# Final half-slot expert: output assembly moved into PSUM accumulation, with a reworked evacuation and store of the four output blocks

A Trainium2 kernel in Tile, reviewed for correctness before it was run.

## The reference

~~~python
import math
import jax, jax.numpy as jnp
from jax import lax
import numpy as np
D_MODEL = 1024
BATCH = 1
SEQ = 256
DEPTH = 2
GRID_W = 64
CTX_LEN = 256
CHUNK = 128
Q_BLOCK = 128
NORM_EPS = 1e-6
ROPE_THETA = 10000.0
SSD_HEADS = 16
SSD_HEAD_DIM = 64
SSD_INNER = SSD_HEADS * SSD_HEAD_DIM
SSD_GROUPS = 2
SSD_STATE = 128
SSD_CONV = 3
SSD_CONV_CH = SSD_INNER + 2 * SSD_GROUPS * SSD_STATE
RET_HEADS = 4
RET_QK_DIM = 128
RET_V_DIM = 256
RET_QK = RET_HEADS * RET_QK_DIM
RET_INNER = RET_HEADS * RET_V_DIM
EVEN_IN = SSD_INNER + SSD_CONV_CH + 2 * SSD_HEADS + 2 * RET_QK + 2 * RET_INNER
EVEN_MIX = SSD_INNER + RET_INNER
DIFF_HEADS = 8
DIFF_HEAD_DIM = 64
DIFF_V_DIM = 2 * DIFF_HEAD_DIM
DIFF_INNER = DIFF_HEADS * DIFF_V_DIM
ODD_IN = 3 * DIFF_INNER
FFN_DENSE = 2816
N_EXPERTS = 8
TOP_K = 2
FFN_EXPERT = 3584
kernel_name = "hybrid_ssd_retention_diffattn_moe_dit"
def rms_norm(x, gain=None):
    xf = x.astype(jnp.float32)
    y = xf * lax.rsqrt(jnp.mean(xf * xf, axis=-1, keepdims=True) + NORM_EPS)
    if gain is not None:
        y = y * gain.astype(jnp.float32)
    return y.astype(x.dtype)
def adaln(cond, w, b):
    m = jax.nn.silu(cond) @ w + b
    return jnp.split(m[..., None, :], 6, axis=-1)
def modulate(x, gain, shift, scale):
    return rms_norm(x, gain) * (1 + scale) + shift
def rope_angles(pos, dim, theta):
    inv = theta ** (-jnp.arange(dim // 2, dtype=jnp.float32) / (dim // 2))
    return pos.astype(jnp.float32)[:, None] * inv[None, :]
def apply_rope(x, ang):
    half = x.shape[-1] // 2
    shape = (1, ang.shape[0]) + (1,) * (x.ndim - 3) + (half,)
    cos = jnp.cos(ang).reshape(shape).astype(x.dtype)
    sin = jnp.sin(ang).reshape(shape).astype(x.dtype)
    x1, x2 = x[..., :half], x[..., half:]
    return jnp.concatenate([x1 * cos - x2 * sin, x1 * sin + x2 * cos], axis=-1)
def rope_2d(x, ang_row, ang_col):
    half = x.shape[-1] // 2
    return jnp.concatenate([apply_rope(x[..., :half], ang_row), apply_rope(x[..., half:], ang_col)], axis=-1)
def dwconv_centred(x, w, b):
    K, C = w.shape
    y = lax.conv_general_dilated(x, w[:, None, :].astype(x.dtype), window_strides=(1,),
                                 padding=[(K // 2, K // 2)], dimension_numbers=('NWC', 'WIO', 'NWC'),
                                 feature_group_count=C)
    return y + b
def chunked_scan(q, k, v, log_a, h0):
    Bsz, L, G, N = q.shape
    R, P = v.shape[-2:]
    nc = L // CHUNK
    qc = q.reshape(Bsz, nc, CHUNK, G, N)
    kc = k.reshape(Bsz, nc, CHUNK, G, N)
    vc = v.reshape(Bsz, nc, CHUNK, G, R, P)
    a_cs = jnp.cumsum(log_a.astype(jnp.float32).reshape(Bsz, nc, CHUNK, G, R), axis=2)
    idx = jnp.arange(CHUNK)
    causal = (idx[:, None] >= idx[None, :])[:, :, None, None]
    diff = a_cs[:, :, :, None] - a_cs[:, :, None, :]
    decay = jnp.exp(jnp.where(causal, diff, -jnp.inf))
    scores = jnp.einsum('bclgn,bcsgn->bclsg', qc, kc)
    y_diag = jnp.einsum('bclsgr,bcsgrp->bclgrp', scores[..., None] * decay, vc)
    to_end = jnp.exp(a_cs[:, :, -1:] - a_cs)
    states = jnp.einsum('bcsgn,bcsgrp->bcgrpn', kc, vc * to_end[..., None])
    a_tot = jnp.exp(a_cs[:, :, -1])
    def step(h, inp):
        s_c, g_c = inp
        return h * g_c[..., None, None] + s_c, h
    h_fin, h_in = lax.scan(step, h0.astype(jnp.float32), (jnp.moveaxis(states, 1, 0), jnp.moveaxis(a_tot, 1, 0)))
    h_in = jnp.moveaxis(h_in, 0, 1)
    y_off = jnp.einsum('bclgn,bcgrpn->bclgrp', qc, h_in) * jnp.exp(a_cs)[..., None]
    y = (y_diag + y_off).reshape(Bsz, L, G, R, P)
    return y.astype(v.dtype), h_fin
def bidir_scan(q, k, v_f, v_b, la_f, la_b, h0_f, h0_b):
    y_f, h_f = chunked_scan(q, k, v_f, la_f, h0_f)
    flip = lambda t: jnp.flip(t, axis=1)
    y_b, h_b = chunked_scan(flip(q), flip(k), flip(v_b), flip(la_b), h0_b)
    return y_f + flip(y_b), h_f, h_b
def even_prepare(h, ang, w_in, conv_w, conv_b, dt_bias, a_log, ret_decay):
    Bsz, L, _ = h.shape
    G, R = SSD_GROUPS, SSD_HEADS // SSD_GROUPS
    cuts = np.cumsum([SSD_INNER, SSD_CONV_CH, 2 * SSD_HEADS, RET_QK, RET_QK, RET_INNER]).tolist()
    z, xbc, dt, rq, rk, rv, rg = jnp.split(h @ w_in, cuts, axis=-1)
    xbc = jax.nn.silu(dwconv_centred(xbc, conv_w, conv_b))
    xs, bm, cm = jnp.split(xbc, [SSD_INNER, SSD_INNER + SSD_GROUPS * SSD_STATE], axis=-1)
    xs = xs.reshape(Bsz, L, G, R, SSD_HEAD_DIM)
    bm = bm.reshape(Bsz, L, G, SSD_STATE)
    cm = cm.reshape(Bsz, L, G, SSD_STATE)
    dt = jax.nn.softplus((dt.reshape(Bsz, L, 2, SSD_HEADS) + dt_bias).astype(jnp.float32))
    log_a = (dt * -jnp.exp(a_log.astype(jnp.float32))).reshape(Bsz, L, 2, G, R)
    xdt = xs[:, :, None] * dt.reshape(Bsz, L, 2, G, R, 1).astype(xs.dtype)
    ssd = (cm, bm, xdt[:, :, 0], xdt[:, :, 1], log_a[:, :, 0], log_a[:, :, 1])
    rq = apply_rope(rq.reshape(Bsz, L, RET_HEADS, RET_QK_DIM), ang)
    rk = apply_rope(rk.reshape(Bsz, L, RET_HEADS, RET_QK_DIM), ang) * (RET_QK_DIM ** -0.5)
    rv = rv.reshape(Bsz, L, RET_HEADS, 1, RET_V_DIM)
    rla = jnp.broadcast_to(-jnp.exp(ret_decay.astype(jnp.float32))[:, None, None, :, None],
                           (2, Bsz, L, RET_HEADS, 1))
    ret = (rq, rk, rv, rv, rla[0], rla[1])
    return ssd, ret, xs, z, rg
def even_finish(ssd_y, ret_y, xs, z, rg, d_skip, ssd_norm, w_out):
    Bsz, L = z.shape[:2]
    y = ssd_y + xs * d_skip.reshape(SSD_GROUPS, -1, 1)
    y = rms_norm(y.reshape(Bsz, L, SSD_INNER) * jax.nn.silu(z), ssd_norm)
    r = rms_norm(ret_y.reshape(Bsz, L, RET_HEADS, RET_V_DIM)).reshape(Bsz, L, RET_INNER) * jax.nn.silu(rg)
    return jnp.concatenate([y, r], axis=-1) @ w_out
def odd_qkv(h, w_in, q_norm, k_norm, ang_row=None, ang_col=None):
    Bsz, L, _ = h.shape
    q, k, v = jnp.split(h @ w_in, 3, axis=-1)
    q = rms_norm(q.reshape(Bsz, L, DIFF_HEADS, 2, DIFF_HEAD_DIM), q_norm)
    k = rms_norm(k.reshape(Bsz, L, DIFF_HEADS, 2, DIFF_HEAD_DIM), k_norm)
    if ang_row is not None:
        q = rope_2d(q, ang_row, ang_col)
        k = rope_2d(k, ang_row, ang_col)
    return q * (DIFF_HEAD_DIM ** -0.5), k, v.reshape(Bsz, L, DIFF_HEADS, DIFF_V_DIM)
def diff_attend(q, k, v, lam):
    s = jnp.einsum('bqhmd,bkhmd->bhmqk', q, k).astype(jnp.float32)
    p = jax.nn.softmax(s, axis=-1)
    a = p[:, :, 0] - lam.astype(jnp.float32) * p[:, :, 1]
    return jnp.einsum('bhqk,bkhe->bqhe', a.astype(v.dtype), v)
def diff_out(o, lam_init, subln, w_out):
    Bsz, L = o.shape[:2]
    o = rms_norm(o, subln) * (1.0 - lam_init)
    return o.reshape(Bsz, L, DIFF_INNER) @ w_out
def swiglu(h, w_gate, w_up, w_down):
    return (jax.nn.silu(h @ w_gate) * (h @ w_up)) @ w_down
def moe(h, w_router, w_gate, w_up, w_down):
    logits = (h @ w_router).astype(jnp.float32)
    top_val, top_idx = lax.top_k(logits, TOP_K)
    top_w = jax.nn.softmax(top_val, axis=-1)
    combine = jnp.sum(jax.nn.one_hot(top_idx, N_EXPERTS, dtype=jnp.float32) * top_w[..., None], axis=-2)
    out = jnp.zeros_like(h)
    for e in range(N_EXPERTS):
        out = out + combine[..., e:e + 1].astype(h.dtype) * swiglu(h, w_gate[e], w_up[e], w_down[e])
    return out
def setup_inputs(seed: int = 0) -> dict:
    key = jax.random.key(seed)
    ks = iter(jax.random.split(key, 64))
    f32 = jnp.float32
    D = D_MODEL
    ne, no = (DEPTH + 1) // 2, DEPTH // 2
    def nrm(shape, scale):
        return jax.random.normal(next(ks), shape, f32) * scale
    def gain(shape):
        return 1.0 + nrm(shape, 0.01)
    x = nrm((BATCH, SEQ, D), 1.0)
    c = nrm((BATCH, D), 1.0)
    ctx = nrm((BATCH, CTX_LEN, D), 1.0)
    c_ctx = nrm((D,), 1.0)
    u = jax.random.uniform(next(ks), (ne, 2, SSD_HEADS), f32)
    dt0 = jnp.exp(u * (math.log(0.1) - math.log(0.001)) + math.log(0.001))
    gam = 1.0 - 2.0 ** (-5.0 - jnp.arange(RET_HEADS, dtype=f32))
    return {
        "x": x, "c": c, "ctx": ctx, "c_ctx": c_ctx,
        "even_w_mod": nrm((ne, D, 6 * D), 0.5 * D ** -0.5),
        "even_b_mod": nrm((ne, 6 * D), 0.01),
        "even_norm1": gain((ne, D)),
        "even_norm2": gain((ne, D)),
        "even_w_in": nrm((ne, D, EVEN_IN), D ** -0.5),
        "even_conv_w": nrm((ne, SSD_CONV, SSD_CONV_CH), SSD_CONV ** -0.5),
        "even_conv_b": nrm((ne, SSD_CONV_CH), 0.01),
        "even_dt_bias": dt0 + jnp.log(-jnp.expm1(-dt0)),
        "even_a_log": jnp.log(jax.random.uniform(next(ks), (ne, 2, SSD_HEADS), f32, 1.0, 16.0)),
        "even_d": gain((ne, SSD_HEADS)),
        "even_ssd_norm": gain((ne, SSD_INNER)),
        "even_ret_decay": jnp.log(-jnp.log(gam)) + nrm((ne, 2, RET_HEADS), 0.05),
        "even_w_out": nrm((ne, EVEN_MIX, D), EVEN_MIX ** -0.5),
        "even_ffn_gate": nrm((ne, D, FFN_DENSE), D ** -0.5),
        "even_ffn_up": nrm((ne, D, FFN_DENSE), D ** -0.5),
        "even_ffn_down": nrm((ne, FFN_DENSE, D), FFN_DENSE ** -0.5),
        "odd_w_mod": nrm((no, D, 6 * D), 0.5 * D ** -0.5),
        "odd_b_mod": nrm((no, 6 * D), 0.01),
        "odd_norm1": gain((no, D)),
        "odd_norm2": gain((no, D)),
        "odd_w_in": nrm((no, D, ODD_IN), D ** -0.5),
        "odd_q_norm": gain((no, DIFF_HEAD_DIM)),
        "odd_k_norm": gain((no, DIFF_HEAD_DIM)),
        "odd_lambda": nrm((no, 4, DIFF_HEAD_DIM), 0.1),
        "odd_subln": gain((no, DIFF_V_DIM)),
        "odd_w_out": nrm((no, DIFF_INNER, D), DIFF_INNER ** -0.5),
        "odd_router": nrm((no, D, N_EXPERTS), D ** -0.5),
        "odd_exp_gate": nrm((no, N_EXPERTS, D, FFN_EXPERT), D ** -0.5),
        "odd_exp_up": nrm((no, N_EXPERTS, D, FFN_EXPERT), D ** -0.5),
        "odd_exp_down": nrm((no, N_EXPERTS, FFN_EXPERT, D), FFN_EXPERT ** -0.5),
    }
def reference(x, c, ctx, c_ctx, even_w_mod, even_b_mod, even_norm1, even_norm2, even_w_in, even_conv_w,
              even_conv_b, even_dt_bias, even_a_log, even_d, even_ssd_norm, even_ret_decay, even_w_out,
              even_ffn_gate, even_ffn_up, even_ffn_down, odd_w_mod, odd_b_mod, odd_norm1, odd_norm2, odd_w_in,
              odd_q_norm, odd_k_norm, odd_lambda, odd_subln, odd_w_out, odd_router, odd_exp_gate, odd_exp_up,
              odd_exp_down):
    Bsz, L, _ = x.shape
    Lc = ctx.shape[1]
    n_rows = L // GRID_W
    row = jnp.broadcast_to(jnp.arange(n_rows)[:, None], (n_rows, GRID_W)).reshape(-1)
    col = jnp.broadcast_to(jnp.arange(GRID_W)[None, :], (n_rows, GRID_W)).reshape(-1)
    ang_row = rope_angles(row, DIFF_HEAD_DIM // 2, ROPE_THETA)
    ang_col = rope_angles(col, DIFF_HEAD_DIM // 2, ROPE_THETA)
    ang_ret_ctx = rope_angles(jnp.arange(Lc), RET_QK_DIM, ROPE_THETA)
    ang_ret_lat = rope_angles(Lc + jnp.arange(L), RET_QK_DIM, ROPE_THETA)
    zeros_ssd = jnp.zeros((Bsz, SSD_GROUPS, SSD_HEADS // SSD_GROUPS, SSD_HEAD_DIM, SSD_STATE), jnp.float32)
    zeros_ret = jnp.zeros((Bsz, RET_HEADS, 1, RET_V_DIM, RET_QK_DIM), jnp.float32)
    xl, xc = x, ctx
    for i in range(DEPTH):
        j = i // 2
        last = i == DEPTH - 1
        if i % 2 == 0:
            sh1, sc1, g1, sh2, sc2, g2 = adaln(c, even_w_mod[j], even_b_mod[j])
            csh1, csc1, cg1, csh2, csc2, cg2 = adaln(c_ctx, even_w_mod[j], even_b_mod[j])
            hl = modulate(xl, even_norm1[j], sh1, sc1)
            hc = modulate(xc, even_norm1[j], csh1, csc1)
            p_args = (even_w_in[j], even_conv_w[j], even_conv_b[j], even_dt_bias[j], even_a_log[j], even_ret_decay[j])
            ssd_c, ret_c, xs_c, z_c, rg_c = even_prepare(hc, ang_ret_ctx, *p_args)
            ssd_l, ret_l, xs_l, z_l, rg_l = even_prepare(hl, ang_ret_lat, *p_args)
            ys_c, hs_f, hs_b = bidir_scan(*ssd_c, zeros_ssd, zeros_ssd)
            yr_c, hr_f, hr_b = bidir_scan(*ret_c, zeros_ret, zeros_ret)
            ys_l, _, _ = bidir_scan(*ssd_l, hs_f, hs_b)
            yr_l, _, _ = bidir_scan(*ret_l, hr_f, hr_b)
            xl = xl + g1 * even_finish(ys_l, yr_l, xs_l, z_l, rg_l, even_d[j], even_ssd_norm[j], even_w_out[j])
            hl = modulate(xl, even_norm2[j], sh2, sc2)
            xl = xl + g2 * swiglu(hl, even_ffn_gate[j], even_ffn_up[j], even_ffn_down[j])
            if not last:
                xc = xc + cg1 * even_finish(ys_c, yr_c, xs_c, z_c, rg_c, even_d[j], even_ssd_norm[j], even_w_out[j])
                hc = modulate(xc, even_norm2[j], csh2, csc2)
                xc = xc + cg2 * swiglu(hc, even_ffn_gate[j], even_ffn_up[j], even_ffn_down[j])
        else:
            sh1, sc1, g1, sh2, sc2, g2 = adaln(c, odd_w_mod[j], odd_b_mod[j])
            csh1, csc1, cg1, csh2, csc2, cg2 = adaln(c_ctx, odd_w_mod[j], odd_b_mod[j])
            hl = modulate(xl, odd_norm1[j], sh1, sc1)
            hc = modulate(xc, odd_norm1[j], csh1, csc1)
            lam_init = 0.8 - 0.6 * math.exp(-0.3 * i)
            lq1, lk1, lq2, lk2 = odd_lambda[j]
            lam = jnp.exp(jnp.sum(lq1 * lk1)) - jnp.exp(jnp.sum(lq2 * lk2)) + lam_init
            q_c, k_c, v_c = odd_qkv(hc, odd_w_in[j], odd_q_norm[j], odd_k_norm[j])
            q_l, k_l, v_l = odd_qkv(hl, odd_w_in[j], odd_q_norm[j], odd_k_norm[j], ang_row, ang_col)
            k_all = jnp.concatenate([k_c, k_l], axis=1)
            v_all = jnp.concatenate([v_c, v_l], axis=1)
            nb = L // Q_BLOCK
            qb = jnp.moveaxis(q_l.reshape(Bsz, nb, Q_BLOCK, DIFF_HEADS, 2, DIFF_HEAD_DIM), 1, 0)
            ob = lax.map(lambda q_blk: diff_attend(q_blk, k_all, v_all, lam), qb)
            o_l = jnp.moveaxis(ob, 0, 1).reshape(Bsz, L, DIFF_HEADS, DIFF_V_DIM)
            xl = xl + g1 * diff_out(o_l, lam_init, odd_subln[j], odd_w_out[j])
            hl = modulate(xl, odd_norm2[j], sh2, sc2)
            xl = xl + g2 * moe(hl, odd_router[j], odd_exp_gate[j], odd_exp_up[j], odd_exp_down[j])
            if not last:
                o_c = diff_attend(q_c, k_c, v_c, lam)
                xc = xc + cg1 * diff_out(o_c, lam_init, odd_subln[j], odd_w_out[j])
                hc = modulate(xc, odd_norm2[j], csh2, csc2)
                xc = xc + cg2 * moe(hc, odd_router[j], odd_exp_gate[j], odd_exp_up[j], odd_exp_down[j])
    return xl
_drawn_inputs = setup_inputs
def setup_inputs(seed=0):
    import zlib
    import numpy as np
    out = dict(_drawn_inputs(seed))
    spreads = {}
    factors = {'even_b_mod': 3.524,
     'even_norm1': 7.446,
     'even_norm2': 8.0,
     'even_conv_b': 8.0,
     'even_d': 200.0,
     'even_ssd_norm': 21.546,
     'odd_b_mod': 3.641,
     'odd_norm1': 30.439,
     'odd_norm2': 21.547,
     'odd_q_norm': 29.17,
     'odd_k_norm': 33.19,
     'odd_lambda': 2.768,
     'odd_subln': 64.0}
    for name, (base, spread) in spreads.items():
        noise = np.random.default_rng([zlib.crc32(name.encode()), seed]).standard_normal(out[name].shape)
        drawn = base * np.exp(spread * noise) if base else spread * noise
        out[name] = __import__('jax').numpy.asarray(drawn.astype(out[name].dtype))
    for name, factor in factors.items():
        out[name] = (out[name] * factor).astype(out[name].dtype)
    return out
~~~

## The kernel before

This version passed the check below.

Parts that the change does not touch are left out, as marked.

~~~python
import math
from contextlib import ExitStack
import numpy as np
import concourse.bass as bass
import concourse.tile as tile
from concourse import mybir
from concourse._compat import with_exitstack
F32 = mybir.dt.float32
F32R = mybir.dt.float32r
BF16 = mybir.dt.bfloat16
I32 = mybir.dt.int32
AF = mybir.ActivationFunctionType
ALU = mybir.AluOpType
AX = mybir.AxisListType
PSUM = bass.MemoryType.PSUM
P = 128
D = 1024
KD = D // P
TT = 4
EPS = 1e-6
FFN = 2816
NE = 8
CAP = P
HALF = 64
ORDER = (0, 7, 1, 6, 2, 5, 3, 4)
SLOTS = (CAP,) * 4 + (HALF,) * 4
FE = 3584
LAM_INIT = 0.8 - 0.6 * math.exp(-0.3)
C_ID, C_LE, C_GE, C_ONE, C_IO, C_FOLD, C_TIE = 0, 128, 256, 384, 512, 640, 672
Z_RF, Z_RB, Z_L1, Z_LB, Z_COS, Z_SIN, Z_CS = 0, 128, 256, 384, 512, 768, 1024
O_C, O_S, O_N = 0, 128, 256
ONE = ("q8", "msb", "m0", "m1", "s1", "s2", "s5")
# ... lines 33 to 118 left out
class Net:
    def __init__(self, ctx, tc, a, out):
        self.tc, self.nc, self.a, self.out = tc, tc.nc, a, out
        pool = lambda n, b=1, **k: ctx.enter_context(tc.tile_pool(name=n, bufs=b, **k))
# ... lines 123 to 128 left out
    def big(self, slot, shape=(P, 4096), dt=F32, name=None):
        return self.pb.tile(list(shape), dt, name=name or f"big{slot}", tag=f"big{slot}")
    def scr(self, tag, shape=(P, 512), dt=F32, bufs=None):
        bufs = bufs or (1 if tag in ONE else 2)
        return self.ps.tile(list(shape), dt, name=tag, tag=tag, bufs=bufs)
    def mm(self, i):
        return self.pp.tile([P, 512], F32, name=f"mm{i}", tag=f"mm{i}", bufs=1)
    def acc(self):
        return self.pp.tile([P, 512], F32, name="acc", tag="acc", bufs=2)
    def tr(self):
        return self.pp.tile([P, 512], F32, name="tr", tag="tr", bufs=2)
# ... lines 140 to 142 left out
    def wraw(self, ap):
        t = self.pw.tile([P, 1024], F32, name="raw", tag="raw", bufs=5)
        self.nc.sync.dma_start(t, ap)
        return t
    def wsplit(self, raw):
        nc = self.nc
        hi = self.pw.tile([P, 1024], F32R, name="hi", tag="hi", bufs=3)
        lo = self.pw.tile([P, 1024], F32R, name="lo", tag="lo", bufs=3)
# ... lines 151 to 153 left out
    def halves(self, ap):
        for u in range(ap.shape[0]):
            yield u, self.wraw(ap[u])
    def mm3(self, ps, lh, ll, rh, rl, first, last, skip=False):
        mm = self.nc.tensor.matmul
        mm(ps, lh, rh, start=first, stop=False, skip_group_check=skip)
        mm(ps, lh, rl, start=False, stop=False, skip_group_check=skip)
        mm(ps, ll, rh, start=False, stop=last, skip_group_check=skip)
    def tok_block(self, ap, h, evac, toks=range(TT), bank0=0, lead=0, tail=0):
        ps = {}
        nu = ap.shape[0]
        def part(u, w, ts):
            for kk in range(2):
                hh, hl = h(2 * u + kk)
                c = slice(512 * kk, 512 * kk + 512)
                for t in ts:
                    if t not in ps:
                        ps[t] = self.mm(bank0 + list(toks).index(t))
                    s = slice(P * t, P * t + P)
                    self.mm3(ps[t], hh[:, s], hl[:, s], w[0][:, c], w[1][:, c], u + kk == 0, u == nu - 1 and kk == 1)
# ... lines 174 to 187 left out
    def feat_block(self, ap, h, evac, lead=0):
        ps = {}
        nu = ap.shape[0]
        def part(u, w, s):
            for kk in range(2):
                hh, hl = h(2 * u + kk)
                for f in range(4):
                    if f not in ps:
                        ps[f] = self.mm(f)
                    c = slice(512 * kk + P * f, 512 * kk + P * f + P)
                    self.mm3(ps[f][:, s], w[0][:, c], w[1][:, c], hh[:, s], hl[:, s],
# ... lines 199 to 240 left out
    def adaln(self, layer, chunks, room=iter(())):
        nc = self.nc
        for j in chunks:
# ... lines 244 to 246 left out
            if big is not None:
                for u in range(2):
                    nc.sync.dma_start(big[:, 4 * u:4 * u + 4, :].rearrange("p (u k) c -> p u (k c)", u=2),
                                      wm[2 * u:2 * u + 2].rearrange("u p c -> p u c"))
                pieces = ((u, big[:, 2 * u:2 * u + 2, :].rearrange("p k c -> p (k c)")) for u in range(4))
# ... lines 252 to 264 left out
            for f in range(4):
                nc.tensor.transpose(pt[:, P * f:P * f + P], ms[:, P * f:P * f + P], self.ident)
            self.mod_put(layer, j, pt.rearrange("p (s f g r) -> p s f r g", s=2, f=2, g=4)[:, :, :, 0:2, :], 2)
    def adaln_v(self, layer, chunks):
        nc = self.nc
        for j in chunks:
            n = 2 if j < 4 else 1
            sums = [self.scr(f"s{i + 1}") for i in range(n)]
            for u, raw in self.halves(self.a[layer + "_wmod"][j]):
                for kk in range(2):
                    k = 2 * u + kk
                    w = raw[:, 512 * kk:512 * kk + 512]
                    for i, t in enumerate(sums):
                        if k == 0:
                            nc.vector.tensor_scalar(t, w, self.cond[:, k, i:i + 1], None, op0=ALU.mult)
                        else:
                            nc.vector.scalar_tensor_tensor(t, w, self.cond[:, k, i:i + 1], t, op0=ALU.mult, op1=ALU.add)
                yield
            for i, t in enumerate(sums):
                pt = self.tr()
                for f in range(4):
                    nc.tensor.transpose(pt[:, P * f:P * f + P], t[:, P * f:P * f + P], self.ident)
                self.mod_put(layer, j, pt.rearrange("p (s f r k) -> p s f r k", s=2, f=2, r=1), 1, i)
    def row(self, layer, part, which, out):
        nc = self.nc
        mod = self.mods[layer][0]
        for j in range(2):
            pt = self.tr()
            for f in range(4):
                k = KD * part + 4 * j + f
                nc.tensor.transpose(pt[:, P * f:P * f + P], mod[:, k, which:which + 1].to_broadcast([P, P]), self.ident)
            nc.scalar.activation(out[:, 512 * j:512 * j + 512], pt, AF.Copy)
    def gates(self, layer, part, n=2):
# ... lines 298 to 300 left out
    def norm_rows(self, xs, outs):
# ... lines 302 to 305 left out
        rs = self.scr("nrs", (P, 4))
        for t, x in enumerate(xs):
            nc.scalar.activation(junk, x, AF.Square, accum_out=ss[:, t:t + 1])
        self.rstd(rs[:, 0:n], ss[:, 0:n], n, 1.0 / D)
        for t, (x, o) in enumerate(zip(xs, outs)):
            if t % 2 == 0:
                nc.vector.tensor_scalar(o, x, rs[:, t:t + 1], None, op0=ALU.mult)
            else:
                nc.scalar.activation(o, x, AF.Copy, scale=rs[:, t:t + 1])
    def modulated(self, layer, part, x, norm, hh, hl, xn):
        nc = self.nc
        v = nc.vector
        A = self.pc.tile([P, KD, 2], F32, name="Acol", tag="Acol", bufs=2)
# ... lines 319 to 321 left out
        def cols(k, i):
# ... lines 323 to 328 left out
            for kk in range(2):
                for t in range(2):
                    nc.tensor.transpose(pt[:, kk, P * t:P * t + P], xn[:, 2 * i + t, P * (k + kk):P * (k + kk) + P],
                                        self.ident)
            hf = self.scr("s4", (P, 2, 256))
            s = slice(256 * i, 256 * i + 256)
# ... lines 335 to 340 left out
    def load_const(self, name, tag=None):
        t = self.pc.tile(list(self.a[name].shape), F32, name=name, tag=tag or name)
        self.nc.sync.dma_start(t, self.a[name])
        return t
    def start(self):
# ... lines 346 to 348 left out
        for t in range(TT):
            nc.sync.dma_start(self.x[:, t, :], self.a["xin"][t])
        self.cond = self.pc.tile([P, KD, 32], F32, name="cond32")
        nc.vector.memset(self.cond, 0.0)
# ... lines 353 to 356 left out
        self.con = self.load_const("con")
        self.ident = self.con[:, C_ID:C_ID + P]
        self.mods = {n: (self.pc.tile([P, 48, 2], F32, name=n + "_mod"), self.load_const(n + "_bmod"))
                     for n in ("even", "odd")}
# ... lines 361 to 393 left out
class Layer0(Net):
    def consts0(self):
# ... lines 396 to 399 left out
        self.small = self.pc.tile([P, 88], F32, name="small")
        nc.sync.dma_start(self.small, self.rep("small", 0, 88))
        gl = self.scr("m0", (P, 256))
        nc.sync.dma_start(gl, a["gl"])
        self.gl = self.pc.tile([P, 256], F32R, name="gl")
        nc.scalar.activation(self.gl, gl, AF.Copy)
        self.wdt = self.scr("s1", (P, 256))
        nc.sync.dma_start(self.wdt, a["w_dt"])
        self.zer = self.load_const("zer")
        b5 = self.big(5, name="b5")
# ... lines 410 to 415 left out
    def layer0(self):
# ... lines 417 to 441 left out
        self.zg = self.pd.tile([2, 2, TT, P, 512], F32, name="zg")
# ... lines 443 to 454 left out
        for t in range(TT):
            nc.sync.dma_start(self.x[:, t, :], a["xin"][t])
        hy = lambda k: (yh[:, k, :], yl[:, k, :])
        uo = lambda j, lo, hi: a["w_out"][j, lo:hi]
# ... lines 459 to 508 left out
    def spill(self, i, j):
        nc = self.nc
        def f(t, ps):
            u = self.scr("s4", bufs=2)
            nc.scalar.activation(u, ps, AF.Copy)
            nc.sync.dma_start(self.zg[i, j, t], u)
        return f
    def gated(self, i, y):
        nc = self.nc
        for t in range(TT):
            for j in range(2):
                u = self.scr("s3")
                nc.sync.dma_start(u, self.zg[i, j, t])
                nc.scalar.activation(u, u, AF.Silu)
                w = y[:, t, 512 * j:512 * j + 512]
# ... lines 524 to 541 left out
    def split_T(self, xt, hh, hl, gain):
        nc = self.nc
        for k in range(KD):
            pt = self.tr()
            for t in range(TT):
                nc.tensor.transpose(pt[:, P * t:P * t + P], xt(t)[:, P * k:P * k + P], self.ident)
            if gain is None:
                nc.scalar.activation(hh[:, k, :], pt, AF.Copy)
# ... lines 550 to 555 left out
    def conv(self, f0, ps):
# ... lines 557 to 559 left out
        for f in range(4):
# ... lines 561 to 575 left out
            if 2 <= j < 4:
                continue
            pt = self.tr()
            for c in range(TT):
                nc.tensor.transpose(pt[:, P * c:P * c + P], dst[:, P * c:P * c + P], self.ident)
            to = self.bm[:, :, P * j:P * j + P] if j < 2 else self.xs[:, :, P * (j - 4):P * (j - 4) + P]
            nc.scalar.activation(to, pt.rearrange("p (c f) -> p c f", c=TT), AF.Copy)
    def dt_part(self, h):
# ... lines 584 to 592 left out
        for k in range(KD):
            for i, m in enumerate(h(k)):
                nc.tensor.matmul(pd, w2[:, k].rearrange("p a b c -> p (a b c)"), m,
                                 start=k + i == 0, stop=k + i == KD)
# ... lines 597 to 599 left out
        for t in range(TT):
            nc.tensor.matmul(ps[:, 32 * t:32 * t + 32], dT[0:64, P * t:P * t + P],
                             self.con[0:64, C_FOLD:C_FOLD + 32], start=True, stop=True)
        N = TT * 32
        n3 = lambda ap: ap.rearrange("p (t c) -> p t c", c=32)
        bc = lambda lo: self.small[:, None, lo:lo + 32].to_broadcast([P, TT, 32])
        new = lambda n, dt=F32: pc.tile([P, N], dt, name=n)
# ... lines 607 to 620 left out
        ea = pc.tile([P, 32], F32, name="ea")
# ... lines 622 to 632 left out
        half = lambda ap, d: n3(ap)[:, :, 16 * d:16 * d + 16]
        for i, (m0, m1) in enumerate(((le, ge), (gt, lt), (one, one))):
            for dr, m in enumerate((m0, m1)):
                o = pa[:, N * i:N * i + N]
                nc.tensor.matmul(half(o, dr), m, half(la, dr), start=True, stop=True)
        self.ex = pc.tile([P, 3 * N], F32, name="dt_ex")
        nc.scalar.activation(self.ex, pa[:, 0:3 * N], AF.Exp)
# ... lines 640 to 642 left out
    def ssd(self):
# ... lines 644 to 652 left out
        for g in range(2):
# ... lines 654 to 656 left out
            for n in range(3):
                for d in range(2):
# ... lines 659 to 661 left out
                    pt = self.tr()
                    nc.tensor.matmul(pt, self.bm[:, c, P * g:P * g + P], vt, start=True, stop=True)
                    new = hin[d][:, n, :]
                    if n:
# ... lines 666 to 672 left out
            for c in range(TT):
                cs = slice(P * c, P * c + P)
                pt = self.tr()
                nc.tensor.matmul(pt[:, 0:P], self.bT[:, g, cs], self.cT[:, g, cs], start=True, stop=True)
                sc = self.scr("ssc", (P, 2, P))
                v.tensor_tensor(sc[:, 0], pt[:, 0:P], le, op=ALU.mult)
# ... lines 679 to 681 left out
                for q in range(2):
                    pe = self.tr()
                    rr = self.scr("q8", (P, 4, 4, P), F32R)
                    four = lambda ap, d: hs(ap, c, d, g)[:, 4 * q:4 * q + 4]
                    for d, (m, tri) in enumerate(((gt, le), (lt, ge))):
                        for i, lx in enumerate((self.la_h, self.la_l)):
                            r = rr[:, 2 * d + i]
                            col = four(lx.bitcast(F32), d)
# ... lines 690 to 705 left out
                    for j in range(4):
                        o = slice(64 * (4 * q + j), 64 * (4 * q + j) + 64)
                        nc.tensor.matmul(py[:, o], w[:, j], xc[:, o], start=q + j == 0, stop=q + j == 4,
                                         skip_group_check=True)
                v.tensor_tensor(hd(xc), hd(xc), wide(self.small[:, 64 + 8 * g:72 + 8 * g]), op=ALU.mult)
                v.tensor_tensor(xc, xc, py, op=ALU.add)
                for d in range(2):
                    if c not in before[d]:
                        continue
                    po = self.tr()
                    nc.tensor.matmul(po, self.cT[:, g, cs], before[d][c], start=True, stop=True)
                    t = self.scr("s0")
                    v.tensor_tensor(hd(t), hd(po), wide(hs(self.eacs, c, d, g)), op=ALU.mult)
# ... lines 719 to 742 left out
    def heads_T(self, t, o, dst):
        nc = self.nc
        pt = self.tr()
        for h in range(4):
            nc.tensor.transpose(pt[:, P * h:P * h + P], o[:, P * h:P * h + P], self.ident)
        nc.scalar.activation(dst[:, :, P * t:P * t + P], pt.rearrange("p (h t) -> p h t", h=4), AF.Copy)
    def retention(self):
# ... lines 750 to 753 left out
        lam = pc.tile([P, 8], F32, name="rlam")
        nc.scalar.activation(lam, self.small[:, 80:88], AF.Exp)
        v.tensor_scalar(lam, lam, -1.0, None, op0=ALU.mult)
        tot = pc.tile([P, 8], F32, name="rtot")
        nc.scalar.activation(tot, lam, AF.Exp, scale=float(P))
        kf = pc.tile([P, 8], F32, name="rkf")
# ... lines 760 to 765 left out
        for hp in range(2):
# ... lines 767 to 770 left out
            for j in range(2):
                h = 2 * hp + j
                e = self.scr("m0")
                for d, (lo, m) in enumerate(((Z_RF, C_LE), (Z_RB, C_GE))):
                    nc.scalar.activation(e[:, P * d:P * d + P], z(lo), AF.Exp, scale=lam[:, 4 * d + h:4 * d + h + 1])
                    v.tensor_tensor(e[:, P * d:P * d + P], e[:, P * d:P * d + P], self.con[:, m:m + P], op=ALU.mult)
# ... lines 777 to 788 left out
            for n in range(3):
                for d in range(2):
# ... lines 791 to 797 left out
                    for j in range(2):
                        nc.tensor.matmul(pt[:, 256 * j:256 * j + 256], kt[:, P * j:P * j + P],
                                         self.rv[:, c, 512 * hp + 256 * j:512 * hp + 256 * j + 256],
                                         start=True, stop=True)
                    new = hin[d][:, n, :]
                    if n:
# ... lines 804 to 811 left out
            for c in range(TT):
                cs = slice(P * c, P * c + P)
                pt = self.tr()
                for j in range(2):
                    nc.tensor.matmul(pt[:, P * j:P * j + P], self.kT[:, 2 * hp + j, cs], self.qT[:, 2 * hp + j, cs],
                                     start=True, stop=True)
                m = self.scr("m1", (P, 2, P))
                v.tensor_tensor(m, two(pt[:, 0:256]), dec, op=ALU.mult)
                py = self.acc()
                for j in range(2):
                    w = slice(256 * j, 256 * j + 256)
                    prod = [(m[:, j], self.rv[:, c, 512 * hp + 256 * j:512 * hp + 256 * j + 256])]
                    prod += [(qs[j, d][:, cs], before[d][c][:, w]) for d in range(2) if c in before[d]]
                    for i, (l, r) in enumerate(prod):
                        nc.tensor.matmul(py[:, w], l, r, start=i == 0, stop=i == len(prod) - 1)
                junk = self.scr("s5", (P, D), BF16)
# ... lines 828 to 835 left out
class Layer1(Layer0):
    def layer1(self):
# ... lines 838 to 840 left out
        odd = self.scr("m0", (P, O_N))
        nc.sync.dma_start(odd, a["odd"])
        gn = self.scr("m1", (P, 256))
        nc.sync.dma_start(gn, self.rep("qkn", 0, 256))
        knc = self.load_const("knc")
        sub = self.load_const("subln")
        self.tabs = self.pc.tile([P, 4, 128], F32, name="tabs", tag="zer")
# ... lines 848 to 854 left out
        lt = self.scr("s1", (P, 256))
        nc.sync.dma_start(lt, self.rep("lam", 0, 256))
        l4 = lt.rearrange("p (a b c) -> p a b c", a=2, b=2)
        lp = self.scr("s2", (P, 2, 64))
        v.tensor_tensor(lp, l4[:, :, 0], l4[:, :, 1], op=ALU.mult)
        l2 = self.pc.tile([P, 2], F32, name="lam2")
        v.tensor_reduce(l2, lp, axis=AX.X, op=ALU.add)
        nc.scalar.activation(l2, l2, AF.Exp)
        self.lam = self.pc.tile([P, 1], F32, name="lam1")
# ... lines 864 to 901 left out
        self.o_ss, self.o_eps = (self.pc.tile([P, 2, 2, 4], F32, name=n) for n in ("o_ss", "o_eps"))
# ... lines 903 to 907 left out
        self.attended(1)
        ps = [self.mm(i) for i in range(4)]
        add = [self.add_x(j) for j in range(2)]
        for group in ([(u, j)] for u, j in ((0, 0), (0, 1), (1, 0), (1, 1), (2, 0))), [[(2, 1), (3, 0), (3, 1)]]:
# ... lines 912 to 926 left out
    def attended(self, i):
# ... lines 928 to 936 left out
        for k in range(4 * i, 4 * i + 4, 2):
            pt = self.tr()
            for kk in range(2):
                for t in range(2):
                    c = 256 * kk + P * t
                    nc.tensor.transpose(pt[:, c:c + P], self.o[:, t, P * (k + kk):P * (k + kk) + P], self.ident)
            p3 = pt.rearrange("p (k s) -> p k s", k=2)
            k2 = slice(k, k + 2)
# ... lines 945 to 970 left out
    def put_T(self, n, dst, scale):
        nc = self.nc
        pt = self.tr()
        for h in range(4):
            nc.tensor.transpose(pt[:, P * h:P * h + P], n[:, P * h:P * h + P], self.ident)
        p3 = pt.rearrange("p (h t) -> p h t", h=4)
        if scale is None:
# ... lines 978 to 980 left out
    def attention(self, heads):
        nc = self.nc
        v = nc.vector
        for h in heads:
            for t in range(2):
# ... lines 986 to 988 left out
                for m in range(2):
                    r = slice(64 * m, 64 * m + 64)
                    ps = self.mm(2 * t + m)
                    nc.tensor.matmul(ps, self.qT1[r, h, qs], self.kT1[r, h, :], start=True, stop=True)
                    v.tensor_reduce(st[:, m:m + 1], ps, axis=AX.X, op=ALU.max, negate=True)
                    e = self.scr(f"s{3 * m}")
                    nc.scalar.activation(e, ps, AF.Exp, bias=st[:, m:m + 1], accum_out=st[:, 2 + m:3 + m])
# ... lines 996 to 1002 left out
                for c in range(4):
                    nc.tensor.transpose(pt[:, P * c:P * c + P], p[0][:, P * c:P * c + P], self.ident)
                at = self.scr(f"s{1 + t}")
                nc.scalar.activation(at, pt, AF.Copy)
# ... lines 1007 to 1013 left out
class Layer1Experts(Layer1):
    def experts_room(self):
        nc = self.nc
        v = nc.vector
        self.moe = self.x[:, 0:2, :]
        wr = self.load_const("router", "dt_u").rearrange("p (k e) -> p k e", e=NE)
        n2 = self.load_const("odd_n2", "even_n2")
# ... lines 1021 to 1025 left out
        new = lambda n, shape, tag=None: self.pc.tile([P] + shape, F32, name=n, tag=tag or n)
# ... lines 1027 to 1035 left out
    def choose(self, t):
# ... lines 1037 to 1044 left out
        for i in range(2):
            pt = self.tr()
            for k in range(4):
                nc.tensor.transpose(pt[:, P * k:P * k + P], x[:, 512 * i + P * k:512 * i + P * k + P], self.ident)
            nc.scalar.activation(xT[i], pt, AF.Copy)
        for k in range(KD):
# ... lines 1051 to 1067 left out
        if t:
            nc.tensor.matmul(pr[:, 0:NE], one, self.sel[:, 0, :], start=True, stop=False)
        nc.tensor.matmul(pr[:, 0:NE], le, sel, start=not t, stop=True)
        self.ranked = v.tensor_tensor(self.rank[:, t, :], pr[:, 0:NE], sel, op=ALU.mult)
        yield
        m = self.scr("rmx", (P, 4))
        v.tensor_reduce(m[:, 0:1], lg, axis=AX.X, op=ALU.max, negate=True)
        nc.scalar.activation(ex, lg, AF.Exp, bias=m[:, 0:1])
        v.tensor_tensor(ex, ex, sel, op=ALU.mult)
# ... lines 1077 to 1079 left out
    def experts(self):
# ... lines 1081 to 1085 left out
        self.sorted()
        for i, n in enumerate(ORDER):
            if n:
                self.eid[n] = nc.values_load(self.ids[0:1, n:n + 1], engines=[mybir.EngineType.SP],
# ... lines 1090 to 1094 left out
        with self.tc.If(more > 0):
            self.nraw, self.wide, self.al_slot, self.rooms = 0, (3, 0, 1), 2, {}
            for t in range(2):
                v.memset(self.moe[:, t, :], 0.0)
            for n in range(NE):
                extra = nc.values_load(self.extra[0:1, n:n + 1], min_val=-P, max_val=256)
                with self.tc.If(extra > 0):
                    self.expert(n, self.gather(n, SLOTS[n]), SLOTS[n], None, False, False)
            for t in range(2):
                for j in range(2):
                    c = slice(512 * j, 512 * j + 512)
                    u = self.scr("s3")
                    v.tensor_tensor(u, self.moe[:, t, c], self.rest[:, 2, c], op=ALU.mult)
                    self.put(t, c, u)
    def sorted(self):
        nc = self.nc
        v = nc.vector
        room = self.pc.tile([P, 384], F32, name="order", tag="dt_ex")
# ... lines 1113 to 1137 left out
        self.place, self.wts = (new([2, NE]) for _ in range(2))
        num = new([2, NE])
        u = self.scr("s3", (P, 2, NE, NE))
        for src, dst in ((self.rank, self.place), (self.cw, self.wts)):
            v.tensor_tensor(u, src[:, :, None, :].to_broadcast([P, 2, NE, NE]),
                            hot[:, None].to_broadcast([P, 2, NE, NE]), op=ALU.mult)
            v.tensor_reduce(dst, u, axis=AX.X, op=ALU.add)
        v.tensor_tensor(u[:, 0], e8(io), hot, op=ALU.mult)
        v.tensor_tensor(u[:, 1], e8(cnt), hot, op=ALU.mult)
        v.tensor_reduce(num, u, axis=AX.X, op=ALU.add)
        v.tensor_scalar(num[:, 0], num[:, 0], -1.0, None, op0=ALU.add)
        self.ids = new([NE]).bitcast(I32)
        v.tensor_copy(self.ids, num[:, 0])
        for lo, hi, cap in ((0, 4, CAP), (4, NE, HALF)):
            v.tensor_scalar(num[:, 1, lo:hi], num[:, 1, lo:hi], -float(cap), None, op0=ALU.add)
        self.extra = new([NE]).bitcast(I32)
        v.tensor_copy(self.extra, num[:, 1])
        top = new([1])
        v.tensor_reduce(top, num[:, 1], axis=AX.X, op=ALU.max)
        v.tensor_scalar(top, top, 0.0, None, op0=ALU.max)
        self.more = new([1]).bitcast(I32)
        v.tensor_copy(self.more, top)
    def put(self, t, c, part):
        r = self.rest[:, t, c]
        self.nc.vector.tensor_tensor(r, r, part, op=ALU.add)
        self.nc.sync.dma_start(self.out[P * t:P * t + P, c], r)
    def gather(self, n, base):
        nc = self.nc
        v = nc.vector
        half = SLOTS[n] == HALF and not base
        w = HALF if half else P
        wts = self.cw if self.place is self.rank else self.wts
        p = self.scr("m0", (P, 2, P))
        io = self.con[:, None, C_IO:C_IO + w].to_broadcast([P, P // w, w])
        for t in range(2):
            r = self.place[:, t, n:n + 1]
            if base:
                rb = self.scr("grk", (P, 1))
                v.tensor_scalar(rb, r, -float(base), None, op0=ALU.add)
                r = rb
            v.tensor_scalar(p[:, t, :].rearrange("p (a b) -> p a b", b=w), io, r, None, op0=ALU.is_equal)
        pn = self.scr("s1", (P, 2, P))
        for t in range(2):
            nc.scalar.activation(pn[:, t, 0:w], p[:, t, 0:w], AF.Copy, scale=self.rs2[:, t:t + 1])
        xg = self.scr("q8", (P, KD, w)) if half else self.scr("q8", (P, 2, KD, P), F32R)
        per = 512 // w
        for k in range(0, KD, per):
            pt = self.tr()
            f = xg if half else self.scr("s4", (P, per, w))
            for kk in range(per):
                for t in range(2):
                    nc.tensor.matmul(pt[:, w * kk:w * kk + w],
                                     self.x[:, 2 + t, P * (k + kk):P * (k + kk) + P], pn[:, t, 0:w],
                                     start=t == 0, stop=t == 1)
            for kk in range(per):
                g, sc, b = pt[:, w * kk:w * kk + w], self.A2[:, k + kk], self.sh2[:, k + kk]
                if n or base or kk % 2:
                    nc.scalar.activation(f[:, kk], g, AF.Identity, scale=sc, bias=b)
                else:
                    v.tensor_scalar(f[:, kk], g, sc, b, op0=ALU.mult, op1=ALU.add)
            if not half:
                nc.scalar.activation(xg[:, 0, k:k + 4, :], f, AF.Copy)
                v.tensor_tensor(xg[:, 1, k:k + 4, :], f, xg[:, 0, k:k + 4, :].bitcast(F32), op=ALU.subtract)
        pt = self.tr()
        for t in range(2):
            nc.tensor.transpose(pt[:, P * t:P * t + P], p[:, t, :], self.ident)
        for t in range(2):
            nc.tensor.matmul(pt[:, 256:257], p[:, t, :], wts[:, t, n:n + 1], start=t == 0, stop=t == 1)
        pT = self.scr("m1", (P, 256), F32 if half else F32R)
        nc.scalar.activation(pT, pt[:, 0:256], AF.Copy)
        wt = self.scr("gw", (P, 1))
        v.tensor_copy(wt, pt[:, 256:257])
        return xg, pT, wt
    def raw2(self, ap):
        n = self.nraw
        self.nraw += 1
        k = n + 5 if n < 0 else n % (2 + 2 * len(self.wide)) - 2
        if n >= 0 and k < 0:
            return [self.wraw(ap[:, 1024 * i:1024 * i + 1024]) for i in range(2)]
        if n == -1:
            t = self.x[:, 0:2, :]
        else:
            key = (k // 2, n < 0)
            if key not in self.rooms:
                self.rooms[key] = self.big(((5, 4) if n < 0 else self.wide)[k // 2], (P, 4, 1024), name="wide")
            t = self.rooms[key][:, 2 * (k % 2):2 * (k % 2) + 2]
        self.nc.sync.dma_start(t.rearrange("p u c -> p (u c)"), ap)
        return [t[:, i] for i in range(2)]
    def weights(self, name, n, *at):
        ap, e = self.a[name], self.eid[n]
        if isinstance(e, int):
            return ap[(e,) + at]
        return ap[(bass.ds(e, 1),) + at].rearrange("o p c -> (o p) c")
    def so_far(self, b):
        t, c = b // 2, slice(512 * (b % 2), 512 * (b % 2) + 512)
        r, pool = self.rest[:, t, c], self.nc.gpsimd
        pool.tensor_tensor(r, self.moe[:, t, c], self.rest[:, 2, c], op=ALU.mult)
        pool.tensor_tensor(r, r, self.x[:, 2 + t, c], op=ALU.add)
    def expert_half(self, n, gathered, base, nxt, first, final):
        nc = self.nc
        v = nc.vector
        mm = nc.tensor.matmul
        xg, pT, w_tok = gathered
        sides = [slice(HALF * i, HALF * i + HALF) for i in range(2)]
        if final:
            self.rest = self.big(self.rest_slot, (P, 3, D), name="rest")
            self.row("odd", 5, 0, self.rest[:, 2])
        ap = self.big(5, (P, FE // P, HALF), name="ef")
        def turn(b, t):
            pt = self.tr()
            for f in range(2):
                nc.tensor.transpose(pt[:, P * f:P * f + P], t[:, P * f:P * f + P], self.ident)
            nc.scalar.activation(ap[:, 4 * b:4 * b + 4, :].rearrange("p (h f) s -> p f h s", h=2),
                                 pt[:, 0:256].rearrange("p (f h s) -> p f h s", f=2, h=2), AF.Copy)
        t = None
        for b in range(FE // 512):
            if final and 2 <= b < 6:
                self.so_far(b - 2)
            ps = self.mm(b % 4)
            for u in range(0, KD, 2):
                raw = self.raw2(self.weights("exp_gu", n, b, u // 2))
                if t is not None and u == 4:
                    with self.tc.issue_after(behind.ins):
                        turn(b - 1, t)
                for i in range(2):
                    k = u + i
                    for g in range(2):
                        for h, s in enumerate(sides):
                            c = 512 * g + 256 * h
                            behind = mm(ps[s, 256 * g:256 * g + 256], xg[:, k, :], raw[i][:, c:c + 256],
                                        start=k + g == 0, stop=k == KD - 1, skip_group_check=True)
            sg = self.scr("s0", (P, 256))
            nc.scalar.activation(sg, ps[:, 0:256], AF.Silu)
            t = self.scr("s3", (P, 256))
            v.tensor_tensor(t, sg, ps[:, 256:512], op=ALU.mult)
        out = self.gather(nxt, base) if nxt is not None else None
        turn(FE // 512 - 1, t)
        py = self.acc()
        nd = FE // P
        for u in range(0, nd, 2):
            raw = self.raw2(self.weights("exp_d", n, u // 2))
            for f in (u, u + 1):
                for j, s in enumerate(sides):
                    mm(py[s], ap[:, f, :], raw[f - u][:, 512 * j:512 * j + 512], start=f == 0, stop=f == nd - 1,
                       skip_group_check=True)
        y = self.scr("s2")
        if final:
            for j, s in enumerate(sides):
                v.scalar_tensor_tensor(y[s], py[s], w_tok[s], self.rest[s, 2, 512 * j:512 * j + 512],
                                       op0=ALU.mult, op1=ALU.mult)
        else:
            nc.scalar.activation(y, py, AF.Copy, scale=w_tok)
        for t in range(2):
            for j, s in enumerate(sides):
                c = slice(512 * j, 512 * j + 512)
                pt = self.tr()
                mm(pt, pT[s, P * t:P * t + P], y[s], start=True, stop=True)
                if final:
                    self.put(t, c, pt)
                else:
                    v.tensor_tensor(self.moe[:, t, c], self.moe[:, t, c], pt, op=ALU.add)
        return out
    def expert(self, n, gathered, base, nxt, first, final):
        nc = self.nc
        v = nc.vector
        xg, pT, w_tok = gathered
        ah = self.big(5, (P, FE // P, P), F32R, "eh")
        al = self.big(self.al_slot, (P, FE // P, P), F32R, "el")
        for b in range(FE // 512):
            pg, pu = self.mm(2 * (b % 2)), self.mm(2 * (b % 2) + 1)
            for u in range(0, KD, 2):
                raw = self.raw2(self.weights("exp_gu", n, b, u // 2))
                for i in range(2):
                    hi, lo = self.wsplit(raw[i])
                    k = u + i
                    for ps, c in ((pg, slice(0, 512)), (pu, slice(512, 1024))):
                        self.mm3(ps, xg[:, 0, k, :], xg[:, 1, k, :], hi[:, c], lo[:, c], k == 0, k == KD - 1)
            sg = self.scr("s0")
            nc.scalar.activation(sg, pg, AF.Silu)
            t = self.scr("s3")
            v.tensor_tensor(t, sg, pu, op=ALU.mult)
            pt = self.tr()
            for f in range(4):
                nc.tensor.transpose(pt[:, P * f:P * f + P], t[:, P * f:P * f + P], self.ident)
            p3 = pt.rearrange("p (f s) -> p f s", f=4)
            nc.scalar.activation(ah[:, 4 * b:4 * b + 4, :], p3, AF.Copy)
            v.tensor_tensor(al[:, 4 * b:4 * b + 4, :], p3, ah[:, 4 * b:4 * b + 4, :].bitcast(F32), op=ALU.subtract)
        out = self.gather(nxt, base) if nxt is not None else None
        py = [self.acc(), self.acc()]
        nd = FE // P
        for u in range(0, nd, 2):
            raw = self.raw2(self.weights("exp_d", n, u // 2))
            w = [self.wsplit(r) for r in raw]
            steps = [(f, j) for f in (u, u + 1) for j in range(2)]
            for f, j in sorted(steps, key=lambda s: s[1]) if u == nd - 2 else steps:
                hi, lo = w[f - u]
                c = slice(512 * j, 512 * j + 512)
                self.mm3(py[j], ah[:, f, :], al[:, f, :], hi[:, c], lo[:, c], f == 0, f == nd - 1)
        for j in range(2):
            c = slice(512 * j, 512 * j + 512)
            yh = self.scr("s1", (P, 512), F32R)
            yl = self.scr("s2", (P, 512), F32R)
            nc.scalar.activation(yh, py[j], AF.Copy, scale=w_tok)
            v.scalar_tensor_tensor(yl, py[j], w_tok, yh.bitcast(F32), op0=ALU.mult, op1=ALU.subtract)
            for t in range(2):
                pt = self.tr()
                s = slice(P * t, P * t + P)
                nc.tensor.matmul(pt, pT[:, s], yh, start=True, stop=False)
                nc.tensor.matmul(pt, pT[:, s], yl, start=False, stop=True)
                m = self.moe[:, t, c]
                if first:
                    v.tensor_copy(m, pt)
                else:
                    v.tensor_tensor(m, m, pt, op=ALU.add)
        return out
@with_exitstack
def body(ctx, tc, a, out):
    Layer1Experts(ctx, tc, a, out).run()
def kernel(**inputs):
    import concourse.bacc as _bacc
    from concourse.bass_utils import run_bass_kernel_spmd as _run
    nc = _bacc.Bacc("TRN2", target_bir_lowering=False, num_devices=1)
    arrays = _layout(inputs)
    a = {n: nc.dram_tensor(n, v.shape, mybir.dt.from_np(v.dtype), kind="ExternalInput").ap() for n, v in arrays.items()}
    out = nc.dram_tensor("out_0_dram", (256, D), F32, kind="ExternalOutput").ap()
    with tile.TileContext(nc) as tc:
        body(tc, a, out)
    r = _run(nc, [arrays], core_ids=[0])
    return r.results[0]["out_0_dram"].reshape(1, 256, D)
~~~

## The change

For the last expert, the running result (residual plus gated sum of the earlier experts) is put into four PSUM banks by identity matmuls while the down projection finishes. The scatter matmul of this expert then accumulates straight onto it. This replaces four vector additions from PSUM at the kernel's tail by plain copies shared between VectorE and ScalarE, each followed at once by its store. The copies go back into `self.rest`, so the overflow branch can still add to the result.

~~~diff
--- before.py
+++ after.py
@@ -1279,8 +1279,13 @@
             for f in (u, u + 1):
                 for j, s in enumerate(sides):
                     mm(py[s], ap[:, f, :], raw[f - u][:, 512 * j:512 * j + 512], start=f == 0, stop=f == nd - 1,
                        skip_group_check=True)
+        if final:
+            banks = [self.mm(i) for i in range(4)]
+            for i, bank in enumerate(banks):
+                mm(bank, self.ident, self.rest[:, i // 2, 512 * (i % 2):512 * (i % 2) + 512], start=True, stop=False,
+                   skip_group_check=True)
         y = self.scr("s2")
         if final:
             for j, s in enumerate(sides):
                 v.scalar_tensor_tensor(y[s], py[s], w_tok[s], self.rest[s, 2, 512 * j:512 * j + 512],
@@ -1289,14 +1294,21 @@
             nc.scalar.activation(y, py, AF.Copy, scale=w_tok)
         for t in range(2):
             for j, s in enumerate(sides):
                 c = slice(512 * j, 512 * j + 512)
+                if final:
+                    pt = banks[2 * t + j]
+                    mm(pt, pT[s, P * t:P * t + P], y[s], start=False, stop=True, skip_group_check=True)
+                    r = self.rest[:, t, c]
+                    if j:
+                        nc.scalar.activation(r, pt, AF.Copy)
+                    else:
+                        v.tensor_copy(r, pt)
+                    nc.sync.dma_start(self.out[P * t:P * t + P, c], r)
+                    continue
                 pt = self.tr()
                 mm(pt, pT[s, P * t:P * t + P], y[s], start=True, stop=True)
-                if final:
-                    self.put(t, c, pt)
-                else:
-                    v.tensor_tensor(self.moe[:, t, c], self.moe[:, t, c], pt, op=ALU.add)
+                v.tensor_tensor(self.moe[:, t, c], self.moe[:, t, c], pt, op=ALU.add)
         return out
     def expert(self, n, gathered, base, nxt, first, final):
         nc = self.nc
         v = nc.vector
~~~

## The check

The check is the build for the chip, then a run in the instruction-level simulator with its race detector on. The run must end, and the outputs must be finite and agree with the reference within bounds. The ways it can end:

A. it passes
B. a data race: two accesses to the same memory (SBUF, PSUM or DRAM) that nothing orders, a PSUM bank conflict among them
C. a semaphore race: a wait that different increments can meet, or an increment or clear that is not ordered with a wait and can change what the wait sees
D. deadlock or hang: instructions wait on each other for ever, whether the build finds the cycle, the simulator stops, or the run times out
E. NaN or inf turns up in an output or on the way
F. wrong values: finite, but they differ from the reference by more than the check allows
G. a read of memory that was never written or still holds another tile's data, or an access out of bounds
H. the build refuses the kernel: no space, an operand or instruction that the hardware rules do not allow, or a check of the builder such as low-precision accumulation
I. the chip stops the program with an error

## The review, before the run

The changed code runs only when `final` is true. `ORDER` ends in slot 4, a `HALF` slot, so this is one pass through `expert_half`, with `nxt` presumably None.

**PSUM seeding and written-bits.** Each bank gets `mm(bank, self.ident, self.rest[...], start=True, stop=False)`, then one `mm(pt, pT[s, ...], y[s], start=False, stop=True)`. The Trainium skill's PSUM page says a VectorE or ScalarE write cannot seed an accumulation, because only TensorE sets the bits. Here the seed goes through the PE. It covers 128 partitions and 512 columns, so every bit the second matmul meets is set and it adds. Each bank holds one group, so no second `start=True` can clear a live one.

**Bank mapping.** The seed for bank `i` takes `self.rest[:, i // 2, 512 * (i % 2):...]`. The consumer takes `banks[2 * t + j]` with column block `j`. For i = 0..3 the pairs are (0,0), (0,1), (1,0), (1,1), which match.

**Slots.** Tags `mm0`..`mm3` have one buffer each, and `acc` and `tr` have two each: 8 banks, unchanged. The loop runs b = 0..6 with `self.mm(b % 4)`, so the last users are b=4 on mm0, b=5 on mm1, b=6 on mm2 and b=3 on mm3. Each is released after the `Silu` and the product that makes `t`. The last `turn` reads `t` and a `tr` tile, not these banks. The seed matmuls wait only for those reads and for `rest`, both produced earlier. Their release waits for the scatter matmuls and copies, which need `py`, `y` and `pT` and no further `mm` slot. There is no cycle.

**`self.rest` as moving operand.** `so_far(b - 2)` runs for b = 2..5 and fills all four blocks on all 128 partitions. GpSimd writes and PE reads, and the tracked dependency orders them. Column block 2, the gate row, comes from `self.row("odd", 5, 0, self.rest[:, 2])` and is not overwritten.

**Write-back.** `v.tensor_copy(r, pt)` or `nc.scalar.activation(r, pt, AF.Copy)` overwrites the block the seed read. All four seeds precede the copies, and each copy depends on its own bank, hence on its own seed. The DMA reads `r` after the copy.

**Overflow branch.** `self.put(t, c, u)` adds to `self.rest[:, t, c]` and stores again. Since the copy stored the full sum in `rest`, its meaning is preserved. The write after the earlier DMA read and the second DRAM write have the same dependencies as before.

**Bank conflicts.** VectorE evacuates banks 0 and 2, ScalarE 1 and 3. The PE may fill another bank meanwhile, but never the one being read. The K=64 row tiles at partitions 0 and 64 go to different banks. Within one bank the K=128 seed precedes the K=64 matmul in PE order.

**Shapes and dtypes.** `ident`, `rest`, `y` and the half-slot `pT` are all F32. `pT` is F32 because `F32 if half`, and `half` holds with base 0. N=512 fills one bank exactly. Both halves of `pT` carry the same one-hot, because `p` repeats the 64 slots twice, so `pT[s]` against `y[s]` is right for either side.

**Numerics.** The identity product in plain F32 keeps the value to fp32 accuracy; zero times a finite entry adds nothing. The sum `rest + contribution` moves from VectorE to the fp32 accumulator. No routing decision follows, so a last-bit change cannot be amplified.

**Non-final path.** The `else` body is simply unindented, and `continue` keeps the final case away from it.

The place that deserves the least trust is the four seeds themselves: they hold every `mm` bank until the end, and the scheduler may place them early among the down projection's matmuls. The slot order above closes that.

Chances: A 93%, B 1.5%, C 0.5%, D 1.5%, E 0.5%, F 1.5%, G 0.5%, H 0.8%, I 0.2%.

Forecast: A

## The result

The version passed the check. It also gave the right result on a Trainium2 chip.

## Which parts matter

Each of these was run through the same check:

- the change without its part at lines 1293 to 1298 (from `pt = self.tr()`) of the kernel before: passed the check

## Why

The change holds because the seed, the addition and the readout of each bank form one chain, and each link is a tracked dependency.

**Seed and accumulate.** `mm(bank, self.ident, self.rest[...], start=True, stop=False, ...)` writes all 128 partitions and all 512 columns of a bank. It overwrites what an earlier product left there and sets every written-bit. The later `mm(pt, pT[s, P * t:P * t + P], y[s], start=False, stop=True, ...)` contracts over only 64 partitions, but its output is again 128 by 512, so every element meets a set bit and adds. One slip breaks this: `start=True` on the second matmul would overwrite the seed, and the output would be the last expert's share alone, finite and wrong (not run).

**Which block goes where.** Bank `i` is seeded from plane `i // 2` and columns `512 * (i % 2)`. It is consumed as `banks[2 * t + j]` and stored to token block `t`, columns `c` of `j`. The two index maps agree for all four banks. Swapping `t` and `j` on one side would exchange banks 1 and 2 (not run).

**Completeness of the seed.** `so_far(b - 2)` runs under `2 <= b < 6`, so its argument takes 0 to 3 and all four blocks of `rest` are written. These calls stand in the gate/up loop, before the seeds in code order. The seeds read what GpSimd wrote, so that dependency is tracked. Plane 2, the gate, is written by `self.row` and is read by `so_far` and by the scaling of `y`, not by a seed.

**Banks and slots.** The loop has `FE // 512` = 7 trips and uses `self.mm(b % 4)`. The last users of mm0 to mm3 are trips 4, 5, 6 and 3. In code order these holders come first and the seeds come after. A seed waits for the `Silu` and the product of its bank's last trip, and neither needs anything the seeds produce. The tags are reused: four `mm`, two `acc` and two `tr` fill the eight banks. A fresh tag would have asked for a ninth (not run).

**Write-back into `rest`.** The copy into `r` overwrites the block that the seed read. It reads the bank, which the scatter matmul wrote after the seed, so the overwrite follows the seed's read. The store reads `r` after the copy. Copying into `rest` also keeps `put` in the overflow branch correct, because that branch adds to the stored total. With the copy aimed at a scratch tile, that branch would have lost the last expert's share (not run).

**What the partial run decides.** The change without its part at lines 1293 to 1298 passed. If that part is only the tail from `pt = self.tr()`, the restored `if final` branch is dead code behind `continue`. If it also takes in the new branch above it, the seeds are written and never read, and the old vector additions give the result. Either way, restoring the old lines does no harm. The run does not isolate the start flags or the bank map; those rest on the code and on the full version's pass.

**Not settled.** Nothing shown says whether the overflow branch was taken, how close the errors came to the bounds, or whether the tail became faster.

## On a chip

The chip gave the right result, so the accumulation onto a matmul-written seed held on silicon for the input used. As the PSUM page of the Trainium skill warns, two engines that meet in one bank and quadrant raise an error and can spoil data; here each bank, once seeded, is read only after its own scatter matmul, which rests on the code. Nothing shown covers other inputs, the overflow branch or the time.

## The review in hindsight

The forecast was right. The deciding step was under "PSUM seeding and written-bits": the seed goes through the PE, covers the whole bank, and each bank holds one group, so the second matmul must add. The bank table and the count of last users over the seven trips closed the next two suspicions, wrong placement and a cycle over slots.

Three small weaknesses remain. The review reports the PSUM page too strongly: by that page a VectorE or ScalarE write leaves the bits as they are, so a later matmul without the start flag adds where a bit is already set and overwrites where it is clear, and zero is the only seed value that is safe either way. The review calls the gate row "Column block 2"; it is plane 2 of a three-plane tile, and the argument is unharmed. It also says that the plain F32 identity product keeps the value to fp32 accuracy. No line of code supports that; the passes show only that the result stays within the check's bounds.

## What to carry to other kernels

When a vector addition after a matmul is replaced by accumulation in PSUM, check that the seed is itself a matmul with the start flag, that it covers every partition and column the later matmul writes, that the later matmul does not start a new group, and that no other start-flagged matmul writes that bank in between. Then match the seed's index map with the consumer's, bank by bank. When bank tags are reused, count the last trip that held each one and confirm that its readers need nothing from the new user. If a later branch still reads the old accumulator tile, check whether it needs the full sum written back to it.
